# A change to a kernel

A Trainium2 kernel in raw Bass. Each change is traced through the code before it is run; then its result is given, and at the end why.

## The inputs

From the reference program:

~~~python
D_MODEL = 1024
BATCH = 1
SEQ = 512
DEPTH = 2
MLA_HEADS = 8
QK_NOPE_DIM = 64
QK_ROPE_DIM = 32
V_HEAD_DIM = 64
Q_LORA_RANK = 384
KV_LORA_RANK = 256
ROPE_THETA = 10000.0
Q_BLOCK = 128
MLA_WIDTH = MLA_HEADS * V_HEAD_DIM
POOL_WINDOWS = (2, 4, 8, 16)
POOL_GROUP_DIM = 64
POOL_WIDTH = len(POOL_WINDOWS) * POOL_GROUP_DIM
SG_HEADS = 4
SG_HEAD_DIM = 64
SG_WIDTH = SG_HEADS * SG_HEAD_DIM
SG_CHUNK = 128
D_MIX = MLA_WIDTH + POOL_WIDTH + SG_WIDTH
IN_COLS = Q_LORA_RANK + KV_LORA_RANK + QK_ROPE_DIM + POOL_WIDTH + 2 * SG_WIDTH
D_FF = -(-(8 * D_MODEL) // (3 * 256)) * 256
EPS = 1e-6
GRID_W = 64
CTX_LEN = 256
N_EVEN = (DEPTH + 1) // 2
N_ODD = DEPTH // 2
H_A = 4
DK_A = 128
DV_A = 128
H_B = 4
DK_B = 64
DV_B = 128
CONV_W = 3
CHUNK = 32
MIX_W = H_A * DV_A + H_B * DV_B
N_HEADS_C = 8
N_KV_C = 2
GROUP_C = N_HEADS_C // N_KV_C
HEAD_DIM = 128
AXIS_DIM = HEAD_DIM // 2
D_QKV_C = (N_HEADS_C + 2 * N_KV_C) * HEAD_DIM
D_FF_2 = ((8 * D_MODEL // 3 + 255) // 256) * 256
def setup_inputs(seed=0):
    out = dict(first_inputs(seed))
    for name, value in second_inputs(seed + 1).items():
        if name != "x":
            out[name + "_2"] = value
    return out
def setup_inputs(seed=0):
    import zlib
    import numpy as np
    out = dict(_drawn_inputs(seed))
    spreads = {}
    factors = {'q_norm': 8.0,
     'kv_norm': 6.834,
     'norm_g_2': 2.742,
     'hgrn_lb_2': 4.798,
     'ab_out_g_2': 8.0,
     'attn_qk_g_2': 8.0}
    for name, (base, spread) in spreads.items():
        noise = np.random.default_rng([zlib.crc32(name.encode()), seed]).standard_normal(out[name].shape)
        drawn = base * np.exp(spread * noise) if base else spread * noise
        out[name] = __import__('jax').numpy.asarray(drawn.astype(out[name].dtype))
    for name, factor in factors.items():
        out[name] = (out[name] * factor).astype(out[name].dtype)
    return out
~~~

## The kernel

This version passes the check below. Parts that the changes do not touch are left out, as marked.

~~~python
from contextlib import ExitStack, contextmanager
import numpy as np
import concourse.bass as bass
from concourse import mybir
F32 = mybir.dt.float32
F32R = mybir.dt.float32r
I32 = mybir.dt.int32
ALU = mybir.AluOpType
ACT = mybir.ActivationFunctionType
AX = mybir.AxisListType
P = 128
T = 512
TC = 256
D = 1024
KD = D // P
# ... lines 16 to 21 left out
J_SCALE = P ** -0.5
F = 2816
FT = F // P
QUARTERS = (6, 6, 6, 4)
# ... lines 26 to 31 stand in the diff
class Tally:
    def __init__(self, known):
        self.known, self.n, self.marks, self.bodies, self.loop = known, {}, {}, {}, {}
    def did(self, engine, *names):
# ... lines 36 to 76 left out
    cols = {}
# ... lines 78 to 131 left out
def build(nc, a, out, scratch, known):
# ... lines 133 to 135 left out
    with ctx:
# ... lines 137 to 143 left out
        cursor = [lowest]
        def keep(name, shape, dtype=F32):
            t = place(name, shape, dtype, cursor[0])
            cursor[0] += (size(shape) + 31) // 32 * 32
            return t
        def lay(start, *wanted):
            made = []
            for name, shape, dtype in wanted:
                made.append(place(name, shape, dtype, start))
                start += (size(shape) + 63) // 64 * 64
            return (*made, start)
# ... lines 155 to 162 stand in the diff
        ncol, eps = keep("ncol", [P, 40]), keep("eps", [P, 1])
        ident, ones = keep("ident", [P, P]), keep("ones", [P, P])
        g_mix, g_ffn = keep("g_mix", [P, DEPTH, KD]), keep("g_ffn", [P, DEPTH, KD])
        g_q, g_kv = keep("g_q", [P, DEPTH, QL // P]), keep("g_kv", [P, DEPTH, KVL // P])
        g_pool, g_final = keep("g_pool", [P, DEPTH, 2]), keep("g_final", [P, KD])
        rope_cols = keep("rope_cols", [P, 4])
        mod, ada_b = keep("mod", [P, DEPTH, 6 * KD, 2]), keep("ada_b", [P, DEPTH, 6 * KD, 2])
        cvec = keep("cvec", [P, KD, 2])
        g_n = keep("g_n", [P, DEPTH, 4, KD])
        mcols = keep("mcols", [P, 4, 4, KD])
        lbe, lbs, lb, lb1 = keep("lbe", [P, 2, 3, HA]), keep("lbs", [P, 2, HA]), keep("lb", [P, 2, HA]), keep("lb1", [P, 2, HA])
        lbn = keep("lbn", [P, 2, HA])
        squared_x = keep("squared_x", [P, 2, 4])
        conv, g_ab, g_qk, gate_b = keep("conv", [P, 3, 4]), keep("g_ab", [P, KD]), keep("g_qk", [P, 2]), keep("gate_b", [16, 1])
# ... lines 177 to 183 stand in the diff
        edges = pool_edge[:, 2:34].rearrange("p (k e t) -> p k e t", k=2, e=2)
        krope, end = lay(stage, ("krope", [P, T], F32))
        ug, vg, end = lay(end, ("ug", [P, 2, T], F32), ("vg", [P, 4, SGW], F32))
# ... lines 187 to 190 left out
        vtok, _ = lay(end, ("vtok", [P, 4, NH * VD], F32))
        pm, pt0, send = lay(vend, ("pm", [P, 4, T], F32), ("pt0", [P, 4, T], F32))
        pt1, _ = lay(latents, ("pt1", [P, 4, T], F32))
        pt = (pt0, pt1)
        prow, vstage = lay(vend, ("prow", [P, 2, T + 2 * PAD], F32))
        pw, pd, vr, _ = lay(vstage, ("pw", [P, 2, T + 2 * PAD], F32), ("pd", [P, 2, T], F32), ("vr", [P, 16], F32))
        vsq, _ = lay(vstage, ("vsq", [P, 4 * SGW], F32))
        qT, kend = lay(send, ("qT", [P, NH, T], F32))
        kT, end1 = lay(kend, ("kT", [P, NH, T], F32))
        posi, posf, posn, _ = lay(send, ("posi", [P, T], I32), ("posf", [P, T], F32), ("posn", [P, T], F32))
        smx, _ = lay(end1, ("smx", [P, 4, 4], F32))
        FH, FL, silu, _ = lay(stage, ("FH", [P, QUARTERS[0], T], F32R), ("FL", [P, QUARTERS[0], T], F32R), ("silu", [P, 2, T], F32))
        w_s, w_sT, w_p, sgrow, _ = lay(stage + 76 * 1024, ("w_s", [P, 4, P], F32), ("w_sT", [P, 4, P], F32),
                                       ("w_p", [P, 2, P], F32), ("sgrow", [P, SGW], F32))
        kc, vc, carryA, carryB, lasting = lay(arena, ("kc", [P, 2, TC], F32), ("vc", [P, 2, 2 * P], F32),
                                              ("carryA", [P, 2, HA, P], F32), ("carryB", [P, 2, 2, 2 * P], F32))
        run32, run128, see, hide, place_, gates, lasting2 = lay(
            lasting, ("run32", [P, T], F32), ("run128", [P, T], F32), ("see", [P, 2, P], F32), ("hide", [P, 2, P], F32),
            ("place", [P, 8, P], F32), ("gates", [P, P], F32))
        place_r, _ = lay(lasting2 - size([P, P]) - size([P, 8, P]), ("place_r", [P, 8, P], F32R))
        silu1, _ = lay(arena, ("silu1", [P, 2, T], F32))
        FH1, FL1, ctxend = lay(lasting2, ("FH1", [P, QUARTERS[0], T], F32R), ("FL1", [P, QUARTERS[0], T], F32R))
        cH, cL, ctxT1, _ = lay(lasting2, ("cH", [P, KD, TC], F32R), ("cL", [P, KD, TC], F32R), ("ctxT1", [P, KD, TC], F32))
        ctxin2, _ = lay(lasting2, ("ctxin2", [P, 2, D], F32))
        ctxin, _ = lay(stage + 76 * 1024, ("ctxin", [P, 2, D], F32))
# ... lines 216 to 218 left out
        class Latent:
            def __init__(self):
# ... lines 221 to 228 left out
                part = lasting2 + 3 * size([P, HA, N])
                whole = part + 2 * size([P, HA, N])
# ... lines 231 to 233 left out
                self.last, self.part = last, part
                self.five_at = last - size([P, 5, N])
                row = size([P, N])
                self.both = [lay(part + k * row, fr(x, N))[0] for k, x in ((0, "rb_both"), (1, "wi_both"))]
# ... lines 238 to 252 left out
                assert e <= part
# ... lines 254 to 257 left out
        class Pass:
            def __init__(self, n, N, start):
                self.n, self.N = n, N
                f = lambda name, *shape: (f"{n}_{name}", [P, *shape], F32)
                fr = lambda name, *shape: (f"{n}_{name}", [P, *shape], F32R)
                self.FH, self.FL, self.silu, e = lay(start, fr("FH", QUARTERS[0], N), fr("FL", QUARTERS[0], N), f("silu", 2, N))
                self.y2, _ = lay(adaend, f("y2", KD, N))
                assert e <= adaend
        class ContextPass:
            def __init__(self):
# ... lines 268 to 277 left out
                part = ctxend + 3 * size([P, HA, N])
                cs1, self.st1, _ = lay(part, f("cs1", N // P + 1, 2 * P), f("st1", N))
                self.ob, _ = lay(part + size([P, HA, N]), f("ob", HA, N))
# ... lines 281 to 296 left out
                self.kH, self.kL, e = lay(arena + size([P, 2, TC]) + size([P, 2, 2 * P]), fr("kH", KD, N), fr("kL", KD, N))
                assert e <= lasting2
        PT_ = Latent()
        PC = ContextPass()
        gained, _ = lay(ctxend + 24 * 1024, ("gained", [P, 4, T], F32))
        ctxT, _ = lay(PT_.part, ("ctxT", [P, KD, TC], F32))
        ra_wk, rb_em, _ = lay(arena, ("ra_wk", [P, T], F32), ("rb_em", [P, T], F32))
# ... lines 304 to 311 left out
        j_kl, j_vl, j_qc, j_pm, j_ptj, cos2, sin2, swap2, jcol, j_end = lay(
            lasting, ("kl", [P, 2, T], F32), ("vl", [P, 4, 2 * P], F32), ("qc", [P, NH, T], F32), ("pj", [P, 4, T + TC], F32),
            ("ptj", [P, 2, T + TC], F32), ("cos2", [P, T], F32), ("sin2", [P, T], F32), ("swap2", [P, P], F32), ("jcol", [P, 4, 8], F32))
        j_y, j_tail = lay(j_end, ("j_y", [P, KD, T], F32))
        j_qH, _ = lay(j_end, ("j_qH", [P, NH, T], F32R))
        j_kH, c_kH, _ = lay(j_tail, ("j_kH", [P, 2, T], F32R), ("c_kH", [P, 2, TC], F32R))
        c_kL, _ = lay(arena, ("c_kL", [P, 2, TC], F32R))
        j_kL, _ = lay(lasting, ("j_kL", [P, 2, T], F32R))
        j_qL, _ = lay(lasting + size([P, 2, T]) + size([P, 4, 2 * P]), ("j_qL", [P, NH, T], F32R))
# ... lines 321 to 327 stand in the diff
        G = [ctx.enter_context(nc.psum_tensor(f"G{i}", [P, 512], F32)) for i in range(4)]
        pairs = [ctx.enter_context(nc.psum_tensor(name, [P, 1024], F32)) for name in ("SS", "MM")]
        S, M = ([pair[:, 512 * i:512 * i + 512] for i in range(2)] for pair in pairs)
        JOINT = [pair[:, T - TC:T + T] for pair in pairs]
        IN_BANKS = {"b0.n1", "b0.n2", "b1.n1", "t.n1", "t.n2", "m.n1", "m.n2"}
        def scaled_rows(n, temp, k, cols):
# ... lines 334 to 343 left out
        raw_loaded = [[sem(f"raw_loaded{b}_{part}") for part in range(2)] for b in range(2)]
        weights_hi, weights_lo = sem("weights_hi"), sem("weights_lo")
# ... lines 346 to 353 left out
        def halves(name):
            return [(f"{name}.{part}{q}", n if part == "gu" else n // 3 * 2 if n == 6 else 2, SLOT if part == "gu" or n == 4 else 2 * n * P)
                    for q, n in enumerate(QUARTERS) for part in ("gu", "dn")]
        def columns_of(p):
            return [(f"{p}.ab", 12, SLOT), (f"{p}.ab12", 1, KD * P), (f"{p}.ab13", 4, SLOT)]
        first, size_of = {}, []
        names = []
        for l in range(DEPTH):
            names += [(f"b{l}.in", 6, SLOT), (f"b{l}.uq", 2, 1536), (f"b{l}.ukv", 1, SLOT), (f"b{l}.o", 4, SLOT)]
# ... lines 363 to 365 left out
        names += [("c.o", 4, SLOT), *columns_of("t"), *halves("c"), ("t.o", 4, SLOT)]
        latent = halves("t")
        names += [*latent[:-1], ("k.kv", 2, SLOT), latent[-1]]
        names += [("m.qkv", 6, SLOT), ("m.o", 4, SLOT)]
        names += halves("m")
        for name, n, cols in names:
# ... lines 372 to 381 left out
        def come(c, part):
            return 16 * sum(n[part] for n in pieces_of[c % 2:c + 1:2])
# ... lines 384 to 392 left out
                    half_of[first[f"{name}.gu{q}"] + j] = len(half_of)
            flush[name, len(places) - 1] = len(half_of) // 2 - 2
        modulations = [(0, b, (0, 1)) for b in range(12)] + [(1, b, (0,)) for b in range(4, 12)] + [(1, b, (0, 1)) for b in range(4)]
# ... lines 396 to 401 stand in the diff
        TURNS = 2 + 2 * DEPTH
        POOLING = 1 + DEPTH
        SIDES = 4 + 1 + 2 + 1
        block = ctx.enter_context(nc.Block())
        passes = {"c": (0, 0, 1), "t": (1, 0, 0), "k": (2, 1, 1), "m": (3, 1, 0)}
        def shift(p, part):
            _, l, v = passes[p]
            return lambda k: mod[:, l, part * KD + k, v:v + 1]
# ... lines 410 to 418 left out
        def _(sp):
            def load(c, pieces):
                assert len(pieces) == sum(pieces_of[c])
                n = pieces_of[c][0]
                for part, some in enumerate((pieces[:n], pieces[n:])):
                    if c >= 2:
                        sp.wait_ge(weights_lo, 2 * (c - 2) + (1 if part == 0 and cut_of[c] <= cut_of[c - 2] else 2))
                    for dst, src in some:
                        sp.dma_start(dst, src).then_inc(raw_loaded[c % 2][part], 16)
            def columns(c, w, c0, cols=2 * P):
                view = slot(c, KD, cols)(raw)
                src = w[:, bass.ds(c0, cols)].rearrange("(k p) m -> p k m", p=P)
                return [(view[:, 2 * q:2 * q + 2, :], src[:, 2 * q:2 * q + 2, :]) for q in range(4)]
# ... lines 432 to 442 left out
            def key_value_weights():
                for n in range(2):
                    c = first["k.kv"] + n
                    load(c, columns(c, a["attn_w_qkv_2"][0], D + n * 2 * P))
            inserted = {("t", 3): key_value_weights}
            def feed_forward(n, w_g, g0, w_u, u0, w_d):
                for q, count in enumerate(QUARTERS):
                    for j in range(count):
                        t = first_tile[q] + j
                        c = first[f"{n}.gu{q}"] + j
                        view = raw[c % 2][:, :].rearrange("p (t k m) -> p t k m", t=2, k=KD)
                        pieces = []
                        for s, (w, at0) in enumerate(((w_g, g0), (w_u, u0))):
                            src = w[:, at0 + t * P:at0 + t * P + P].rearrange("(k p) m -> p k m", p=P)
                            pieces += [(view[:, s, 4 * i:4 * i + 4, :], src[:, 4 * i:4 * i + 4, :]) for i in range(2)]
# ... lines 458 to 461 left out
                    for c in range(first[f"{n}.dn{q}"], first[f"{n}.dn{q}"] + (4 if count == 6 else 2)):
                        cols = size_of[c] // count
                        o = (c - first[f"{n}.dn{q}"]) * cols
                        view = slot(c, count, cols)(raw)
                        src = w_d[first_tile[q] * P:first_tile[q + 1] * P, o:o + cols].rearrange("(k p) m -> p k m", p=P)
                        cuts = [count * i // 4 for i in range(5)]
                        load(c, [(view[:, cuts[i]:cuts[i + 1], :], src[:, cuts[i]:cuts[i + 1], :]) for i in range(4)])
# ... lines 469 to 501 left out
            def first_block_weights(l):
# ... lines 503 to 508 left out
                view = raw[(c + 2) % 2][:, :].rearrange("p (t k m) -> p t k m", t=2, k=KD)
                rows = w.rearrange("(k p) m -> p k m", p=P)
                r0 = QL + KVL
                load(c + 2, [(view[:, 0], rows[:, :, r0 - P:r0]), (view[:, 1, :, 0:96], rows[:, :, r0 - 64:r0 + 32]),
                             (view[:, 1, :, 96:112], rows[:, :, r0 + 16:r0 + 32]),
                             (view[:, 1, :, 112:128], rows[:, :, r0:r0 + 16])])
# ... lines 515 to 518 left out
                for n in range(2):
                    c = first[f"b{l}.uq"] + n
                    view = raw[c % 2][:, 0:1536].rearrange("p (k h m) -> p k h m", k=3, h=4)
                    src = a["w_uq"][l].rearrange("(k p) (h m) -> p k h m", p=P, h=NH)[:, :, 4 * n:4 * n + 4, :]
                    load(c, [(view[:, k, :, d:d + m], src[:, k, :, s0:s0 + m])
                             for k in range(3) for d, s0, m in ((0, 0, QK), (96, 80, 16), (112, 64, 16))])
                c = first[f"b{l}.ukv"]
                view = raw[c % 2][:, :].rearrange("p (t k h m) -> p t k h m", t=2, k=2, h=NH)
                src = a["w_ukv"][l].rearrange("(k p) (h t m) -> p t k h m", p=P, h=NH, t=2)
                load(c, [(view[:, t, k], src[:, t, k]) for t in range(2) for k in range(2)])
# ... lines 529 to 533 left out
            def column_weights(p):
# ... lines 535 to 538 left out
                view = slot(c + 12, KD, P)(raw)
                rows = w.rearrange("(k p) m -> p k m", p=P)
                load(c + 12, [(view[:, 4 * q:4 * q + 4, d:d + m], rows[:, 4 * q:4 * q + 4, s0:s0 + m])
# ... lines 542 to 565 left out
            for t in range(4):
                sp.wait_ge(dve_done, at("dve", f"out.{t}1"))
                sp.dma_start(out[0, t * P:t * P + P, :], xtok[:, t, :]).then_inc(stored, 16)
            sp.wait_ge(stored, 16 * 4)
        @block.gpsimd
        def _(pool):
# ... lines 572 to 592 left out
                for g in range(2):
                    pool.dma_start(b_s[32 * g:32 * g + 1, :, :], a["b_s"][l:l + 1].rearrange("o (k g) p -> o g k p", g=2)[:, g]).then_inc(sides_loaded, 16)
                pool.dma_start(sgrow[:, :], a["sg_norm"][l:l + 1, :].broadcast_to([P, SGW])).then_inc(sides_loaded, 16)
            def low_parts(c0, c1):
# ... lines 597 to 603 stand in the diff
            pool.dma_start(rope_cols[:, :], a["tables"][:, c0:c0 + n]).then_inc(turns_loaded, 16)
            pool.dma_start(posi[:, :], a["positions"][0:1, :].broadcast_to([P, T])).then_inc(turns_loaded, 16)
            for dst, name in ((g_q, "q_norm"), (g_kv, "kv_norm")):
                for l in range(DEPTH):
# ... lines 608 to 646 left out
        def _(act):
# ... lines 648 to 650 left out
            def hi(c):
                if c >= CHUNKS:
                    return
                assert c == hi_made[0], (c, hi_made)
                hi_made[0] += 1
                if c >= 2:
# ... lines 657 to 663 stand in the diff
                    act.wait_ge(pe_done, at("pe", f"{n}.sq{k - 2}"))
                elif stats_before[0]:
                    act.wait_ge(pe_done, at("pe", stats_before[0]))
                nc.scalar.activation(sq[:, k % 2, 0:src.shape[-1]], src, ACT.Square).then_inc(act_done, did("act", f"{n}.sq{k}"))
            stats_before = [None]
            def root(n, count, width, bank=M[0]):
                if n == "m.n1":
                    act.wait_ge(pe_done, at("pe", f"{n}.sq{KD - 1}"))
                    nc.scalar.activation(rstd[0:1, :], M[0][0:1, :], ACT.Copy).then_inc(act_done, did("act", f"{n}.row"))
# ... lines 673 to 678 left out
            def root_of_fresh(n):
                act.wait_ge(dve_done, at("dve", f"{n}.n2.var"))
                nc.scalar.activation(ncol[:, 12:16], squared_x[:, int(n == "m"), :], ACT.Sqrt, bias=eps[:, 0:1], scale=1.0 / D)\
# ... lines 682 to 700 left out
            def rounded(n, K, H, free, cols=T, shift=None, k0=0, temp=ht, late=None, late_at=None, then=None):
                for k in range(k0, K):
# ... lines 703 to 709 left out
                    else:
                        nc.scalar.activation(H[:, k, 0:cols], scaled_rows(n, temp, k, cols), ACT.Copy).then_inc(act_done, did("act", f"{n}.H{k}"))
# ... lines 712 to 735 left out
            def first_mixing(l):
# ... lines 737 to 746 left out
                for k in range(3):
# ... lines 748 to 750 left out
                    nc.scalar.activation(latq[:, k, :], G[k][:, :], ACT.Copy).then_inc(act_done, did("act", f"{n}.latq{k}"))
# ... lines 752 to 754 left out
                nc.scalar.activation(latkv[:, 0, :], G[3][:, :], ACT.Copy).then_inc(act_done, did("act", f"{n}.latkv0"))
                hi(c + 3)
                act.wait_ge(pe_done, at("pe", f"{n}.kv1"))
                nc.scalar.activation(latkv[:, 1, :], G[0][:, :], ACT.Copy).then_inc(act_done, did("act", f"{n}.latkv1"))
                def lat_fresh(k):
                    act.wait_ge(act_done, at("act", f"{n}.latkv1"))
                def pool_rows(k):
                    act.wait_ge(pe_done, at("pe", f"{n}.p{k}"))
                    nc.scalar.activation(prow[:, k, PAD:PAD + T], G[2 + k][:, :], ACT.Copy).then_inc(act_done, did("act", f"{n}.prow{k}"))
# ... lines 764 to 789 left out
                nc.scalar.activation(w_sT[:, :, :].rearrange("p g q -> p (g q)"), G[2][:, :], ACT.Copy).then_inc(act_done, did("act", f"{n}.wsT"))
# ... lines 791 to 795 left out
                for h in range(NH):
                    act.wait_ge(pe_done, at("pe", f"{n}.qh{h}"))
                    nc.scalar.activation(qT[0:NOPE, h, :], G[(h + 3) % 4][0:NOPE, :], ACT.Copy).then_inc(act_done, did("act", f"{n}.qn{h}"))
# ... lines 799 to 802 left out
                for h in range(NH):
# ... lines 804 to 808 left out
                    nc.scalar.activation(kT[0:NOPE, h, :], G[(h // 2 + 3) % 4][r:r + 64, :], ACT.Copy).then_inc(act_done, did("act", f"{n}.kn{h}"))
# ... lines 810 to 815 left out
                def token_values(k):
                    act.wait_ge(pe_done, at("pe", f"{n}.vt{k}"))
                    nc.scalar.activation(vtok[:, k, :], G[k][:, :], ACT.Copy).then_inc(act_done, did("act", f"{n}.vt{k}"))
# ... lines 819 to 832 left out
            def turned_context(half):
                for i in range(2):
                    act.wait_ge(pe_done, at("pe", f"ctx.{half}"))
                    dst = (ctxT1 if half < 2 else ctxT)[:, 4 * half % 8 + 2 * i:4 * half % 8 + 2 * i + 2, :]
                    nc.scalar.activation(dst.rearrange("p k t -> p (k t)"), S[i][:, :], ACT.Copy)\
                        .then_inc(act_done, did("act", f"ctx.{2 * half + i}"))
            def context_columns(x_fresh):
                ps, N, c = PC, TC, first["c.ab"]
                norm = lambda k0, k1: rounded("b1.n2", k1, hH, f"b1.o{KD - 1}", k0=k0)
                def evict(dst, name, j, func=ACT.Copy, **kw):
# ... lines 843 to 856 left out
                root("c.n1", N // P, D)
# ... lines 858 to 869 left out
                root("b1.n2", T // P, D)
# ... lines 871 to 902 left out
            def context_recurrence():
# ... lines 904 to 923 left out
                for z in range(2 * HA):
# ... lines 925 to 928 left out
                    nc.scalar.activation(sq[:, 1, 0:N], S[0][:, 0:N], ACT.Copy).then_inc(act_done, did("act", f"{m}.kt"))
# ... lines 930 to 935 left out
                nc.scalar.activation(ps.ktb[:, :, :].rearrange("p k t -> p (k t)"), S[1][:, :], ACT.Copy).then_inc(act_done, did("act", "c.ktb"))
# ... lines 937 to 949 left out
                for name, dst, src in zip(("rb", "wi", "em"), ps.both, (rb, wi, em)):
                    nc.scalar.activation(dst[0:64, :], src, ACT.Copy).then_inc(act_done, did("act", f"c.{name}.H"))
# ... lines 952 to 976 left out
                for k in range(KD):
# ... lines 978 to 980 left out
                    nc.scalar.activation(hH[:, k, 0:N], ht[:, k % 2, 0:N], ACT.Copy).then_inc(act_done, did("act", f"c.m.H{k}"))
# ... lines 982 to 990 left out
            def final_roots():
                root("fin", T // P, D)
                act.wait_ge(dve_done, at("dve", "t.n1.kept"))
                nc.scalar.activation(ncol[:, 12:16], ncol[:, 12:16], ACT.Sqrt, bias=eps[:, 0:1], scale=1.0 / D).then_inc(act_done, did("act", "t.n1.root"))
                root_before[0] = "t.n1.bc"
            def joint_high(q):
                h, i = divmod(q, 4)
                act.wait_ge(pe_done, at("pe", f"m.pv{q}"))
                nc.scalar.activation(hH[:, h, i * P:i * P + P], G[2 * (q % 2) + 1][:, TC:TC + P], ACT.Copy).then_inc(act_done, did("act", f"m.oH{q}"))
            def spread(n, s):
# ... lines 1001 to 1004 left out
                nc.scalar.activation(pt[h % 2][:, :, i * P:i * P + P], turned_bank(i)[:, :].rearrange("p (k t) -> p k t", k=4), ACT.Copy)\
                    .then_inc(act_done, did("act", f"{n}.ptA{s}"))
            def high_out(n, h):
                r = 64 * (h % 2)
                act.wait_ge(pe_done, at("pe", f"{n}.pv{h}"))
                nc.scalar.activation(hH[r:r + 64, h // 2, :], G[3][r:r + 64, :], ACT.Copy).then_inc(act_done, did("act", f"{n}.aH{h}"))
# ... lines 1011 to 1014 left out
            for t in range(4):
# ... lines 1016 to 1021 left out
                if t == 3:
                    act.wait_ge(act_done, here())
                    nc.scalar.activation(rstd[:, 4:8], rstd[:, 0:4], ACT.Sqrt, bias=eps[:, 0:1], scale=1.0 / D).then_inc(act_done, did("act", "b0.n1.root"))
                act.wait_ge(pe_done, at("pe", f"x.{t}"))
                nc.scalar.activation(xT[:, 0:4, t * P:t * P + P], G[2 * (t % 2)][:, :].rearrange("p (k t) -> p k t", k=4), ACT.Copy)\
# ... lines 1027 to 1051 left out
            def latent_columns():
                ps, n = PT_, "t"
                c = first["t.ab"]
                def evict(dst, name, j, bank, func=ACT.Copy, **kw):
# ... lines 1056 to 1064 left out
                root("c.y1", TC // P, D)
# ... lines 1066 to 1074 left out
                root("c.n2", TC // P, D)
# ... lines 1076 to 1135 left out
            def latent_recurrence():
# ... lines 1137 to 1152 left out
                def keys(u):
# ... lines 1154 to 1156 left out
                    nc.scalar.activation(rstd[:, 0:TC], G[2][:, 0:TC], ACT.Copy).then_inc(act_done, did("act", f"t.A{u}.kt"))
# ... lines 1158 to 1169 left out
                for k, bank in enumerate((M[0], M[1])):
                    act.wait_ge(pe_done, at("pe", f"t.ktb{k}"))
                    nc.scalar.activation(ps.ktb[:, k, :], bank[:, :], ACT.Copy).then_inc(act_done, did("act", f"t.ktb{k}"))
                act.wait_ge(pe_done, at("pe", f"t.A{UNITS - 1}.o"))
                for name, dst in zip(("rb", "wi"), ps.both):
                    nc.scalar.activation(dst[0:64, :], held[name], ACT.Copy).then_inc(act_done, did("act", f"t.{name}.H"))
# ... lines 1176 to 1202 left out
            def high_head(k):
# ... lines 1204 to 1207 left out
                nc.scalar.activation(hH[:, k, :], gate, ACT.Copy).then_inc(act_done, did("act", f"t.m.H{k}"))
# ... lines 1209 to 1244 left out
            def key_values():
# ... lines 1246 to 1265 left out
                for g in range(2):
                    act.wait_ge(pe_done, at("pe", "k.k1"))
                    nc.scalar.activation(kc[:, g, :], S[0][:, g * TC:g * TC + TC], ACT.Copy).then_inc(act_done, did("act", f"k.k{g}"))
                hi(c + 3)
                for k in range(TC // P):
                    act.wait_ge(pe_done, at("pe", "k.v1"))
                    nc.scalar.activation(vc[:, k, :], S[1][:, k * 2 * P:k * 2 * P + 2 * P], ACT.Copy).then_inc(act_done, did("act", f"k.v{k}"))
# ... lines 1273 to 1279 left out
            def projected(n, y, N, K, after=()):
                c = first[f"{n}.o"]
                for k in range(K):
                    act.wait_ge(pe_done, at("pe", f"{n}.o{k}"))
                    nc.scalar.activation(y[:, k, :], out_bank(n, k)[:, 0:N], ACT.Copy).then_inc(act_done, did("act", f"{n}.y{k}"))
# ... lines 1285 to 1330 left out
            def head(j):
# ... lines 1332 to 1335 left out
                nc.scalar.activation(turned(g), G[j % 4][:, :], ACT.Copy).then_inc(act_done, did("act", f"m.h{g}"))
# ... lines 1337 to 1344 left out
            def head_high(g):
                act.wait_ge(dve_done, at("dve", f"m.rot{g}"))
                nc.scalar.activation(in_parts(g)[0], turned(g), ACT.Copy).then_inc(act_done, did("act", f"m.gH{g}"))
            for g in range(2):
                act.wait_ge(dve_done, at("dve", f"k.kn{g}"))
                nc.scalar.activation(c_kH[:, g, :], kc[:, g, :], ACT.Copy).then_inc(act_done, did("act", f"m.cH{g}"))
# ... lines 1351 to 1371 left out
            for k in range(4):
                act.wait_ge(pe_done, at("pe", f"m.v{k}"))
                nc.scalar.activation(j_vl[:, k, :], G[(k + 2) % 4][:, 0:2 * P], ACT.Copy).then_inc(act_done, did("act", f"m.v{k}"))
            hi(c + 7)
            stats_before[0] = f"m.p{NH // 2}.sum"
            for s in range(4 * NH + 4):
# ... lines 1378 to 1381 left out
                if 3 <= s <= 4 * NH + 2:
# ... lines 1383 to 1386 left out
                    nc.scalar.activation(j_ptj[:, q % 2, 0:T], G[2 * (q % 2)][:, :], ACT.Copy).then_inc(act_done, did("act", f"m.pt{q}"))
# ... lines 1388 to 1397 left out
        def _(dve):
# ... lines 1399 to 1445 left out
            def parted(k, n, N=T):
# ... lines 1447 to 1449 left out
                V.tensor_tensor(hL[:, k, 0:N], ht[:, k % 2, 0:N], hH[:, k, 0:N].bitcast(F32), ALU.subtract).then_inc(dve_done, did("dve", f"{n}.mL{k}"))
# ... lines 1451 to 1480 left out
            def feed_forward(n, total, N=T, FH=FH, FL=FL, silu=silu, fresh=False, between=iter(()), last=None):
                for q, count in enumerate(QUARTERS):
                    for j in range(count):
# ... lines 1484 to 1491 left out
                        V.tensor_tensor(FL[:, j, :], up, FH[:, j, :].bitcast(F32), ALU.subtract).then_inc(dve_done, did("dve", f"{n}.FL{t}"))
# ... lines 1493 to 1517 left out
            def first_mixing(l):
# ... lines 1519 to 1581 left out
                V.tensor_reduce(vr[:, :], vsq[:, :].rearrange("p (a m) -> p a m", m=64), AX.X, ALU.add).then_inc(dve_done, did("dve", f"{n}.vsum"))
# ... lines 1583 to 1619 left out
                def largest(s):
                    dve.wait_ge(pe_done, at("pe", f"{n}.sc{s}"))
                    dve.wait_ge(dve_done, here())
                    V.tensor_reduce(smx[:, s % 4, 0:1], SCORES[s % 4][:, :], AX.X, ALU.max).then_inc(dve_done, did("dve", f"{n}.mx{s}"))
# ... lines 1624 to 1642 left out
            def bounds_low():
# ... lines 1644 to 1648 left out
                for r in range(3):
                    V.tensor_tensor(lbe[:, :, r, :], lbe[:, :, r, :], lbs[:, :, :], ALU.subtract).then_inc(dve_done, did("dve", "lb.x"))
# ... lines 1651 to 1689 left out
            def joint_low(q):
# ... lines 1691 to 1693 left out
                V.tensor_tensor(hL[:, h, cut], G[2 * (q % 2) + 1][:, TC:TC + P], hH[:, h, cut].bitcast(F32), ALU.subtract).then_inc(dve_done, did("dve", f"m.oL{q}"))
# ... lines 1695 to 1704 left out
            def columns(p, parts):
                i, l, v = passes[p]
                dve.wait_ge(dve_done, here())
                for r in parts:
                    part = (1, 2, 4, 5)[r]
# ... lines 1710 to 1753 left out
            def context_recurrence():
# ... lines 1755 to 1880 left out
                low, ss = rstd[:, 0:N], sq[:, 1, N:2 * N]
# ... lines 1882 to 1910 left out
                def out_b(z):
# ... lines 1912 to 1925 left out
                    else:
                        own(V.tensor_tensor(low, M[0][:, 0:N], low, ALU.mult), f"{m}.oo")
                        dve.wait_ge(dve_done, here())
                        own(V.tensor_tensor(ps.ob[:, h, :], ps.ob[:, h, :], low, ALU.add), f"{m}.o")
# ... lines 1930 to 1957 left out
                def rest(k):
                    dve.wait_ge(act_done, at("act", f"c.m.H{k}"))
                    own(V.tensor_tensor(hL[:, k, 0:N], ht[:, k % 2, 0:N], hH[:, k, 0:N].bitcast(F32), ALU.subtract), f"m.L{k}")
# ... lines 1961 to 2036 left out
            def fresh_normed(n, y, x):
# ... lines 2038 to 2041 left out
                def rest(k):
                    dve.wait_ge(act_done, at("act", f"{n}.n2.H{k}"))
                    V.scalar_tensor_tensor(hL[:, k, :], scaled_rows(f"{n}.n2", ht, k, T), sh(k), hH[:, k, :].bitcast(F32), ALU.add, ALU.subtract)\
# ... lines 2045 to 2073 left out
            def second_half(ps, x, p, y1, between=iter(())):
# ... lines 2075 to 2078 left out
                if n == "m":
                    added_sums("m.y2")
                    roots("m.y2")
                    for t in range(4):
                        for half in range(2):
                            dve.wait_ge(pe_done, at("pe", f"out.{t}{half}"))
                            dve.wait_ge(dve_done, here())
                            o = xtok[:, t, half * 512:half * 512 + 512]
# ... lines 2087 to 2132 left out
            def gate_rows():
# ... lines 2134 to 2142 left out
                own(V.scalar_tensor_tensor(lf, lf, 0.0, e, ALU.min, ALU.subtract), "lf")
# ... lines 2144 to 2150 left out
                own(V.tensor_tensor(ra, ig, bl, ALU.subtract), "ra")
                own(V.tensor_tensor(rb, bl, mrow, ALU.subtract), "rb")
# ... lines 2153 to 2165 left out
            def context_feed_forward(between):
                ps, total = PC, PC.y2
                for q, count in enumerate(QUARTERS):
                    for j in range(count):
# ... lines 2170 to 2176 left out
                        V.tensor_tensor(ps.FL[:, j, :], up, ps.FH[:, j, :].bitcast(F32), ALU.subtract).then_inc(dve_done, did("dve", f"c.FL{t}"))
# ... lines 2178 to 2191 left out
            def latent_recurrence():
# ... lines 2193 to 2200 left out
                def decays(u):
# ... lines 2202 to 2213 left out
                    own(V.tensor_tensor(mids[:, o:o + nch], b3[:, :, last], b3[:, :, mid], ALU.subtract), f"A{u}.mid")
                    own(V.tensor_tensor(inchunks(e1), b3, b3[:, :, mid:mid + 1].broadcast_to([P, nch, CHUNK]), ALU.subtract), f"A{u}.x0")
# ... lines 2216 to 2270 left out
                for name, dst in zip(("rb", "wi"), ps.both):
                    dve.wait_ge(act_done, at("act", f"t.{name}.H"))
                    own(V.tensor_tensor(dst[64:128, :], held[name], dst[0:64, :].bitcast(F32), ALU.subtract), f"{name}.L")
# ... lines 2274 to 2309 left out
                def sums_b(u):
# ... lines 2311 to 2314 left out
                    own(V.scalar_tensor_tensor(dcol, bank[:, :, P], -1.0, ps.colE[:, 2 * half:2 * half + 2, 32 * d + h], ALU.mult, ALU.max), f"B{u}.low")
# ... lines 2316 to 2359 left out
            def low_head(k):
                gate = PT_.ga[:, k, :] if k < HA else PT_.gb[:, k - HA, :]
                dve.wait_ge(act_done, at("act", f"t.m.H{k}"))
                own(V.tensor_tensor(hL[:, k, :], gate, hH[:, k, :].bitcast(F32), ALU.subtract), f"m.L{k}")
# ... lines 2364 to 2451 left out
            def head_low(g):
                high, low = in_parts(g)
                dve.wait_ge(act_done, at("act", f"m.gH{g}"))
                dve.wait_ge(dve_done, here())
                V.tensor_tensor(low, turned(g), high.bitcast(F32), ALU.subtract).then_inc(dve_done, did("dve", f"m.gL{g}"))
            for g in range(2):
                dve.wait_ge(act_done, at("act", f"m.cH{g}"))
                V.tensor_tensor(c_kL[:, g, :], kc[:, g, :], c_kH[:, g, :].bitcast(F32), ALU.subtract).then_inc(dve_done, did("dve", f"m.cL{g}"))
# ... lines 2460 to 2476 left out
            for s in range(4 * NH + 4):
# ... lines 2478 to 2485 left out
                if s < 4 * NH:
# ... lines 2487 to 2489 left out
                    V.tensor_reduce(col[:, 2:3], JOINT[s % 2][:, :], AX.X, ALU.max).then_inc(dve_done, did("dve", f"m.mx{s}"))
# ... lines 2491 to 2505 left out
            second_half(PM, xT, "m", j_y, last_gains())
        @block.tensor
        def _(pe):
# ... lines 2509 to 2513 left out
                        last = mm(dst, x, y, start=(k == 0 and j == 0), stop=(k == K - 1 and j == 2))
                return last
            def streamed(c, groups, joint=False):
# ... lines 2517 to 2529 stand in the diff
                    keep_busy(n, 8)
                order = HEAD_ORDER if n == "t.m" else range(K)
                for k in order:
                    came(n, k)
                    for i, (dst, left, right, mark) in enumerate(groups):
                        (lh, ll), (rh, rl) = left(k), right(k)
                        for j, (x, y) in enumerate(((lh, rh), (lh, rl), (ll, rh))):
                            last = mm(dst, x, y, start=(k == order[0] and j == 0 and not (joint and i)), stop=(k == K - 1 and j == 2 and not (joint and i == 0)))
# ... lines 2538 to 2541 left out
            def came(n, k):
                if n == "b0.n1" and k == KD // 2:
                    pe.wait_ge(weights_lo, 2)
                if n == "t.m" and k == HEAD_ORDER[1]:
                    turned_head(HA - 1)
# ... lines 2547 to 2553 stand in the diff
                pe.wait_ge(weights_lo, 2 * c + 2)
            stats_before = [None]
            AWAKE = {"b0.n1", "b0.n2", "b1.n1", "t.y1", "t.n2", "t.y2", "m.n1", "m.y1", "m.n2", "m.y2"}
# ... lines 2557 to 2627 left out
            def sums(p):
# ... lines 2629 to 2631 left out
                _, _, vs, _, part = piece(p)
# ... lines 2633 to 2636 left out
                for b in range(4):
                    for v in range(nv):
                        last = mm((M[1], S[1])[p % 2][:, nv * b + v:nv * b + v + 1], part[:, p % 2, v, b * P:b * P + P], ones[:, 0:1], start=True, stop=True)
                last.then_inc(pe_done, did("pe", f"ada.sum{p}"))
            def feed_forward(n, N=T, FH=FH, FL=FL, freed=(), between=iter(())):
                X = features(hH, hL, N)
# ... lines 2643 to 2648 left out
                for q, count in enumerate(QUARTERS):
                    for j in range(count):
                        t = first_tile[q] + j
                        c = first[f"{n}.gu{q}"] + j
                        groups = [(G[2 * (t % 2) + s][:, 0:N], KD, side(s), X, f"{n}.{g}{t}") for s, g in enumerate(("gate", "up"))]
                        free_banks()
                        if t == 0:
                            chunk(c)
                            opening(f"{n}.n2", KD, [(dst, weights_of(c, view), X, mark) for dst, _, view, _, mark in groups])
# ... lines 2658 to 2682 left out
                        next(between, None)
                for _ in between:
                    pass
# ... lines 2686 to 2705 stand in the diff
                pe.wait_ge(dve_done, at("dve", f"{n}.L{K - 1}"))
            def first_mixing(l):
                n = f"b{l}"
# ... lines 2709 to 2713 left out
                X = features(hH, hL)
                def project(c, b, bank, name, view=None):
                    three(bank[:, :], KD, weights_of(c, view or blocks(2 * P)(b)), X).then_inc(pe_done, did("pe", f"{n}.{name}"))
# ... lines 2717 to 2720 left out
                opening(f"{n}.n1", KD, [(G[b][:, :], weights_of(c, blocks(2 * P)(b)), X, f"{n}.q{b}") for b in range(2)])
# ... lines 2722 to 2768 left out
                def queries(h0, h1):
                    for h in range(h0, h1):
# ... lines 2771 to 2778 left out
                        view = lambda w, k: w[:, 0:1536].rearrange("p (k h m) -> p k h m", k=3, h=4)[:, k, h % 4, :]
                        three(G[(h + 3) % 4][:, :], 3, weights_of(c, view), features(cqH, cqL)).then_inc(pe_done, did("pe", f"{n}.qh{h}"))
# ... lines 2781 to 2828 left out
            def out_first(n, b, ks):
                view = blocks(2 * P)(b)
                c = first[f"{n}.o"]
                for k in ks:
                    for j, (x, y) in enumerate(((WH, hH), (WH, hL), (WL, hH))):
                        last = mm(G[b][:, :], view(x[c % 2], k), y[:, k, :], start=(k == 0 and j == 0), stop=(k == NH // 2 - 1 and j == 2))
# ... lines 2835 to 2905 left out
            def columns(ps, H, L, opened, order, after):
                n, N, nsc = ps.n, ps.N, ps.sc
                c = first[f"{n}.ab"]
                X = features(H, L, N)
# ... lines 2910 to 2927 left out
                def pair(j, name, reader, j0):
                    groups = []
                    for b in range(2):
                        free()
                        groups.append((G[len(order) % 4][:, 0:N], KD, blocks(2 * P)(b), X, f"{n}.{name}{j0 + b}"))
                        order.append((reader[0], f"{n}.{reader[1]}{j0 + b}"))
                    if j == 0:
                        chunk(c)
                        opening(opened, KD, [(dst, weights_of(c, view), X, mark) for dst, _, view, _, mark in groups])
# ... lines 2937 to 2952 left out
                three(S[0][:, 0:N], KD, weights_of(c + 12, blocks(P)(0)), X).then_inc(pe_done, did("pe", f"{n}.bg"))
# ... lines 2954 to 3105 left out
            def context_feed_forward(between):
                X = features(PC.nH, PC.nL, TC)
# ... lines 3108 to 3116 left out
                for q, count in enumerate(QUARTERS):
                    for j in range(count):
# ... lines 3119 to 3121 left out
                        groups = [(bank[:, s * TC:s * TC + TC], KD, side(s), X, f"c.{g}{t}") for s, g in enumerate(("gate", "up"))]
                        free_bank()
                        if t == 0:
                            chunk(c)
                            opening("c.n2", KD, [(dst, weights_of(c, view), X, mark) for dst, _, view, _, mark in groups], joint=True)
                        else:
                            streamed(c, groups, joint=True)
# ... lines 3129 to 3132 left out
                    for k in range(0, KD, 2):
# ... lines 3134 to 3137 left out
                        lowered(c, [(bank[:, s * TC:s * TC + TC], cols, o + s * P, f"c.dn{q}.{k + s}") for s in range(2)], count,
                                FX, [f"c.FL{first_tile[q + 1] - i}" for i in (2, 1)] if k == 0 else None, joint=True)
# ... lines 3140 to 3289 left out
            def key_values():
# ... lines 3291 to 3303 left out
                X = features(PC.kH, PC.kL, TC)
                ready("k.n1", KD)
                chunk(c)
                for g in range(2):
                    three(S[0][:, g * TC:g * TC + TC], KD, weights_of(c, blocks(2 * P)(g)), X).then_inc(pe_done, did("pe", f"k.k{g}"))
# ... lines 3309 to 3330 left out
            def last_out(n, c):
                k, view = KD - 1, blocks(2 * P)(1)
# ... lines 3333 to 3489 left out
            def joint_out(b, ks):
                co = first["m.o"]
                view = blocks(2 * P)(b)
# ... lines 3493 to 3568 left out
    _, known = program(({}, {}))
# ... lines 3570 to 3572 left out
~~~

## The check

Each version is built for the chip and then run in the instruction-level simulator with its race detector on. The run must end, and the outputs must be finite and agree with the reference within bounds. A version can fail by a data race, a semaphore race, a deadlock, NaN or inf, wrong values, a read of memory that it has not written, or a refusal by the build. The simulator fills memory that was never written with NaN and refuses most reads of bytes that still belong to an earlier tile.

## Change 1, to the kernel above

~~~diff
--- before.py
+++ after.py
@@ -26,6 +26,7 @@
 SLOT = 2048
 PIECES = 4
 PAD = 16
+APART = 32
 CHUNK = 32
 HA = 4
 DKB = 64
@@ -155,8 +156,8 @@
         xT = keep("xT", [P, KD, T])
         hH, hL = keep("hH", [P, KD, T], F32R), keep("hL", [P, KD, T], F32R)
         raw = [keep(f"raw{s}", [P, SLOT]) for s in range(2)]
-        WH = [keep(f"WH{s}", [P, SLOT], F32R) for s in range(2)]
-        WL = [keep(f"WL{s}", [P, SLOT], F32R) for s in range(2)]
+        WH = [keep(f"WH{s}", [P, SLOT + APART], F32R) for s in range(2)]
+        WL = [keep(f"WL{s}", [P, SLOT + APART // (1 + s)], F32R) for s in range(2)]
         sq = keep("sq", [P, 2, T])
         ht = keep("ht", [P, 2, T])
         rstd = keep("rstd", [P, T])
@@ -177,7 +178,7 @@
         mlast = keep("mlast", [64, 1])
         dec = keep("dec", [P, 2, 4])
         mids, steps = keep("mids", [P, 2, T // CHUNK + 2]), keep("steps", [P, 4, TC // CHUNK])
-        arena = (cursor[0] + 63) // 64 * 64
+        arena = (cursor[0] + 127) // 128 * 128
         trig, stage = lay(arena + size([P, 2, T]), ("trig", [P, T], F32))
         pool_edge, bsel, b_s, w_n, e = lay(arena, ("pool_edge", [P, 34], F32), ("bsel", [33, P], F32), ("b_s", [33, 2, P], F32), ("w_n", [P, 2, P], F32))
         assert e <= arena + size([P, 2, T])
@@ -321,7 +322,7 @@
         five_rows = {"t": lay(PT_.five_at, ("t_five", [P, 5, T], F32))[0],
                      "m": lay(j_tail + size([P, 2, T]) + size([P, 2, TC]), ("m_five", [P, 5, T], F32))[0]}
         in_parts = lambda g: (j_qH[:, g, :], j_qL[:, g, :]) if g < NH else (j_kH[:, g - NH, :], j_kL[:, g - NH, :])
-        PM = Pass("m", T, lasting)
+        PM = Pass("m", T, lasting + 128)
         xin, _ = lay(latents, ("xin", [P, 4, D], F32))
         xtok, _ = lay(lasting + 28 * 1024, ("xtok", [P, 4, D], F32))
         gdiag, _ = lay(arena, ("gdiag", [P, KD, P], F32))
@@ -396,6 +397,11 @@
         assert len(half_of) == 2 * len(modulations)
         def piece(p):
             return (*modulations[p], (adaw0, adaw1), acc)
+        beside = {first[name] + i for name, n, _ in names if name[0] in "ck" for i in range(n)}
+        def high(c):
+            return WH[c % 2][:, APART // 2:APART // 2 + SLOT] if c in beside else WH[c % 2][:, 0:SLOT]
+        def low(c):
+            return WL[c % 2][:, APART // 2:APART // 2 + SLOT] if c in beside else WL[c % 2][:, 0:SLOT]
         def slot(c, k, cols):
             return lambda t: t[c % 2][:, 0:k * cols].rearrange("p (k m) -> p k m", k=k)
         CONSTS = DEPTH + 1 + 2 + 6 * DEPTH + 6 + 3 + 3
@@ -597,7 +603,7 @@
                 for c in range(c0, c1):
                     for part, cut in enumerate(parts(c)):
                         pool.wait_ge(weights_hi, 2 * c + part + 1)
-                        nc.gpsimd.tensor_tensor(WL[c % 2][:, cut], raw[c % 2][:, cut], WH[c % 2][:, cut].bitcast(F32), ALU.subtract)\
+                        nc.gpsimd.tensor_tensor(low(c)[:, cut], raw[c % 2][:, cut], high(c)[:, cut].bitcast(F32), ALU.subtract)\
                             .then_inc(weights_lo, 1)
             sides(0)
             c0, n = a["at"]["rope_cols"]
@@ -657,7 +663,7 @@
                     act.wait_ge(pe_done, at("pe", f"used.{c - 2}"))
                 for part, cut in enumerate(parts(c)):
                     act.wait_ge(raw_loaded[c % 2][part], come(c, part))
-                    nc.scalar.activation(WH[c % 2][:, cut], raw[c % 2][:, cut], ACT.Copy).then_inc(weights_hi, 1)
+                    nc.scalar.activation(high(c)[:, cut], raw[c % 2][:, cut], ACT.Copy).then_inc(weights_hi, 1)
             def square(n, k, src, fresh):
                 fresh(k)
                 if k >= 2:
@@ -2517,13 +2523,13 @@
                 pe.wait_ge(weights_hi, 2 * c + 2)
                 for i, (dst, K, view, X, mark) in enumerate(groups):
                     for k in range(K):
-                        high, low = X(k)
-                        mm(dst, view(WH[c % 2], k), high, start=(k == 0 and not (joint and i)), stop=False)
-                        mm(dst, view(WH[c % 2], k), low, start=False, stop=False)
+                        xh, xl = X(k)
+                        mm(dst, view(high(c), k), xh, start=(k == 0 and not (joint and i)), stop=False)
+                        mm(dst, view(high(c), k), xl, start=False, stop=False)
                 pe.wait_ge(weights_lo, 2 * c + 2)
                 for i, (dst, K, view, X, mark) in enumerate(groups):
                     for k in range(K):
-                        last = mm(dst, view(WL[c % 2], k), X(k)[0], start=False, stop=(k == K - 1 and not (joint and i == 0)))
+                        last = mm(dst, view(low(c), k), X(k)[0], start=False, stop=(k == K - 1 and not (joint and i == 0)))
                     last.then_inc(pe_done, did("pe", mark))
             def opening(n, K, groups, joint=False):
                 if n not in ("t.n2", "m.n2"):
@@ -2547,7 +2553,7 @@
                 pe.wait_ge(act_done, at("act", f"{n}.H{k}"))
                 pe.wait_ge(dve_done, at("dve", f"{n}.L{k}"))
             def weights_of(c, view):
-                return lambda k: (view(WH[c % 2], k), view(WL[c % 2], k))
+                return lambda k: (view(high(c), k), view(low(c), k))
             def features(H, L, cols=T):
                 return lambda k: (H[:, k, 0:cols], L[:, k, 0:cols])
             def chunk(c):
@@ -2686,20 +2692,20 @@
                 for engine, name in (*freed[-2], *freed[-1]):
                     pe.wait_ge(dve_done, at(engine, name))
             def lowered(c, outs, count, X, lows, joint=False):
-                part = lambda w, k, cols, o: w[c % 2][:, k * cols + o:k * cols + o + P]
+                part = lambda w, k, cols, o: w[:, k * cols + o:k * cols + o + P]
                 pe.wait_ge(weights_hi, 2 * c + 2)
                 for ks in (range(count - 2), range(count - 2, count - 1), range(count - 1, count)):
                     if lows and ks[0] >= count - 2:
                         pe.wait_ge(dve_done, at("dve", lows[ks[0] - count]))
                     for i, (dst, cols, o, mark) in enumerate(outs):
                         for k in ks:
-                            high, low = X(k)
-                            mm(dst, part(WH, k, cols, o), high, start=(k == 0 and not (joint and i)), stop=False)
-                            mm(dst, part(WH, k, cols, o), low, start=False, stop=False)
+                            xh, xl = X(k)
+                            mm(dst, part(high(c), k, cols, o), xh, start=(k == 0 and not (joint and i)), stop=False)
+                            mm(dst, part(high(c), k, cols, o), xl, start=False, stop=False)
                 pe.wait_ge(weights_lo, 2 * c + 2)
                 for i, (dst, cols, o, mark) in enumerate(outs):
                     for k in range(count):
-                        last = mm(dst, part(WL, k, cols, o), X(k)[0], start=False, stop=(k == count - 1 and not (joint and i == 0)))
+                        last = mm(dst, part(low(c), k, cols, o), X(k)[0], start=False, stop=(k == count - 1 and not (joint and i == 0)))
                     last.then_inc(pe_done, did("pe", mark))
             def ready(n, K):
                 pe.wait_ge(act_done, at("act", f"{n}.H{K - 1}"))
~~~

### Trace

1. Hunks in order.
   - `APART = 32` is a new constant.
   - `WH[s]` grows to 2080 columns. `WL[0]` grows to 2080 and `WL[1]` to 2064.
   - The `arena` rounding goes from 64 to 128 bytes.
   - `PM` starts at `lasting + 128`.
   - `beside`, `high(c)` and `low(c)` are new. Chunks whose names begin with c or k use columns 16:2064, the others 0:2048.
   - GpSimd `low_parts` and ScalarE `hi` write through the helpers.
   - `streamed`, `weights_of` and `lowered` read through them, and the old locals `high, low` become `xh, xl`.
   - No semaphore, PSUM bank or start/stop flag changes.

2. Are the slices inside their tensors? `APART // 2` is 16, so the shifted slice is 16:2064. `WH[0]` and `WH[1]` have 2080 columns. `WL[0]` has 2048 + 32 // 1 = 2080. `WL[1]` has 2048 + 32 // 2 = 2064, so an odd shifted chunk ends exactly at its last column. All four cases are in bounds. The shift is 64 bytes and the elements have 4 bytes, so the SBUF page's element alignment rule is met.

3. Is `beside` filled from complete data? It walks `names` after the loop `for name, n, cols in names:`. The same `first` is read below at `half_of[first[f"{name}.gu{q}"] + j]`. First letters c and k cover `c.ab`, `c.ab12`, `c.ab13`, `c.o`, the `c.gu` and `c.dn` chunks and `k.kv`. Names beginning b, t and m stay at column 0. The comprehension has its own scope, so it overwrites no outer `name` or `n`. The engine bodies run after the helpers exist.

4. Do writer and reader agree on a chunk? Take an even c in `c.ab`. ScalarE writes `high(c)[:, cut]`, which for a cut starting at 0 is physical column 16 onward. GpSimd reads `raw[c % 2][:, cut]` and `high(c)[:, cut]`, and writes `low(c)[:, cut]`. TensorE reads `view(high(c), k)` and `view(low(c), k)` through `weights_of`. All three derive the offset from the same c. For `c.ab12`, of size 1024, `blocks(P)(0)` with KD = 8 stays in logical columns 0:1024. For an odd `b0.in` chunk, everyone uses 0:2048.

5. The down chunks go through `lowered`. `part` used to index `w[c % 2]` and now takes the already selected slice. All three calls pass `high(c)` or `low(c)`. With count 6 and `cols` 2 * n * P / 6 = 256, the last read is 5 * 256 + 128 + 128 = 1536, the chunk size. With count 4, `cols` is 512 and the last read ends at 3 * 512 + 3 * 128 + 128 = 2048. Both lie inside the slice, and both are written by `hi` over `parts(c)`.

6. `streamed` calls `high(c)` where `high` used to be a local. Had an assignment to `high` remained there, the call would meet an unbound or wrong object. The diff renames it to `xh, xl` in `streamed` and `lowered`. Printed leftovers are `low, ss = rstd[:, 0:N], ...` and `high, low = in_parts(g)`. Both are inside VectorE helper functions, and VectorE never calls the new helpers. No printed assignment at the ScalarE, GpSimd or TensorE level shadows them.

7. Which readers still index the tensors directly? `out_first` has `for j, (x, y) in enumerate(((WH, hH), (WH, hL), (WL, hH)))` and `view(x[c % 2], k)`. With a c or k name it would read 16 columns early. Its operand is `y[:, k, :]` at full T = 512 into `G[b][:, :]`, and its stop is at `NH // 2 - 1` = 3, the last attention feature written by `high_out`. The context pass has N = 256 and fills only `hH[:, k, 0:N]`. This is therefore the b0/b1 projection, whose chunks sit at column 0. The bodies of `last_out`, `joint_out` and `blocks` are left out. `joint_out` names `first["m.o"]`, also unshifted.

8. `out_first` passes the whole handle (2080 columns, 2064 for `WL[1]`) where helpers now pass a 2048-column slice. A view that regrouped `w[:, :]` would see another row length. The body of `blocks` is omitted, so this is not decided here. The printed uq view slices `w[:, 0:1536]` first, and weights passed through `weights_of` arrive with 2048 columns either way.

9. Can a shifted chunk race its neighbour in the slot? Chunk c at 16:2064 overlaps chunk c - 2 at 0:2048 with different cuts, so part-wise ordering would not be enough. `hi(c)` waits for `used.{c - 2}` before either part, so all TensorE reads of c - 2 are complete. That chunk's use required `weights_lo` at 2(c - 2) + 2, so both GpSimd parts of c - 2 had also finished reading WH. GpSimd writes WL for c only after `weights_hi` reaches 2c + part + 1, which is after that same wait. The order covers the whole slot, at any offset. The raw loads keep their old extents and waits.

10. Placement of the arena. The tensors grow by 128 + 128 + 128 + 64 = 448 bytes. The kept tensors now sum to 113632 bytes above `lowest`, rounding to 113664. The old 113184 rounded to 113216 if `lowest` is a multiple of 64. Arena tensors thus move together by 448 bytes and keep their mutual overlaps. The farthest printed ends are `ctxin` at arena + 92160 and `m_five` at arena + 92800, or 206464 above `lowest`. That is about 6,400 bytes below the about 208 KiB that the SBUF page leaves usable. `lowest` and some lay chains are omitted, so the whole total cannot be formed.

11. `PM` is the one relative move. FH takes 12288, FL 12288 and silu 4096, so silu now ends at `lasting + 28800`. `xtok` starts at `lasting + 28672`, a new overlap of 128 bytes: the end of `silu[:, 1]` with the start of `xtok[:, 0]`. ScalarE's last silu write precedes VectorE's FL product. VectorE writes `xtok` only after `pe_done` for `out.00` and after `dve.wait_ge(dve_done, here())`, and the out transposes follow the complete second half. No silu access remains then. Nothing reads those xtok columns before VectorE writes them, as far as the printed lines show.

12. The other end of that move: FL now reaches 128 bytes into `pj`, which starts at lasting + 24576, and silu already lay inside it. The m feed-forward needs `m.n2`, which follows every attention product, so `pj` is dead by then. `assert e <= adaend` now needs 128 bytes more. The value of `adaend` is in omitted lines, so its slack is unseen.

13. Weighing. No printed line gives a race, a wrong column, an unwritten read or an illegal operand. What remains is unseen: the slack at `adaend`, the total space, and any direct WH reader for c or k chunks in omitted lines. The riskiest new access is the ScalarE write of a shifted chunk over columns of its unshifted predecessor, closed by `act.wait_ge(pe_done, at("pe", f"used.{c - 2}"))`. The forecast is that this version passes.

Verdict before the run: it passes the check (chance of passing: 80 in 100).

### Result

The version read memory that it had not written, or went out of bounds.

~~~text
RuntimeError: Attempt to read data for sbuf tensor xtok_252 (id: 209) accessed memory that's potentially conflicting with
  - m_silu_249 (line 144, 
~~~

## Trying a fix

The message, cut after "line 144, ", refuses a read of xtok_252 (id 209) over bytes it still holds for m_silu_249. The 144 is a source line listed for silu. From `lasting`, FH and FL take 12288 bytes each and silu 4096. `PM = Pass("m", T, lasting + 128)` therefore ends silu at 28800, while `xtok` stays at 28 * 1024 = 28672. Before the change they met exactly. Step 11 counted those 128 bytes, but its order of accesses did not satisfy the check. A repair must make the ranges disjoint. Moving `xtok` up would end it at 45184, inside `sin2`, which begins at 45056, with `adaend` unseen. The weight columns do not depend on `PM`, so only its start goes back. This also removes FL's overlap with `pj`.

~~~diff
--- before.py
+++ after.py
@@ -323,5 +323,5 @@
                      "m": lay(j_tail + size([P, 2, T]) + size([P, 2, TC]), ("m_five", [P, 5, T], F32))[0]}
         in_parts = lambda g: (j_qH[:, g, :], j_qL[:, g, :]) if g < NH else (j_kH[:, g - NH, :], j_kL[:, g - NH, :])
-        PM = Pass("m", T, lasting + 128)
+        PM = Pass("m", T, lasting)
         xin, _ = lay(latents, ("xin", [P, 4, D], F32))
         xtok, _ = lay(lasting + 28 * 1024, ("xtok", [P, 4, D], F32))
~~~

With `PM` at `lasting`, silu ends at 28672, where `xtok` begins, and the arena tensors regain the relative places of the passing kernel. No space is added, and the shifted weight columns and 128-byte rounding remain. The refused read concerns the output tensor, so most of the kernel had likely run. A wrong-valued direct reader of shifted weights in left-out lines could still show in the final comparison, but a pass is expected. Chance of passing: 88 in 100.

The patched version passed the check.

The pass bears out that ending `silu` where `xtok` begins removes the refusal, and the check finds no other fault in the patched version. The patch also takes away FL's overlap with `pj`, so the pass does not show whether that overlap alone would have been refused. The patched version was not run on a chip. The patch cures the fault and gives up the 128-byte start of `PM`. The shifted weight columns stay. "A repair must make the ranges disjoint" is too strong: `xtok` shares bytes with `pj` in the passing kernel.

## Why change 1 failed

The deciding rule is the checker's, from the message and the stated check: a read is refused where bytes still belong to an earlier tile. The first kernel was protected because the two tensors touched without sharing a byte. Why those bytes belonged to `silu` at that read is not shown.

Harm on a chip is not settled: the writing instruction is left out.

The trace in hindsight. Step 11 went wrong. It found the exact pair and the right arithmetic, "a new overlap of 128 bytes", then closed it by liveness: "No silu access remains then." That addressed a race. The check also refuses a read of bytes that still belong to an earlier tile, and the absence of a later silu access does not settle that separate rule. "Nothing reads those xtok columns before VectorE writes them" was asserted as well, although the instruction that fills `o` is not printed.

The printed constant gave a warning: `28 * 1024` in `xtok` was silu's end, and the change moved one side of that boundary only. Step 13 then ranked a well-ordered weight slot as the riskiest access and dropped the new overlap, whose two placing lines are printed; its forecast of a pass was wrong. The patched version keeps that slot's shift and order, and passes.

The 448-byte growth and the kept sum of 113632 bytes in step 10 recount correctly. The arena's move by 448 bytes does not follow from the step's condition that `lowest` is a multiple of 64: if `lowest` is 64 above a multiple of 128, the 128-byte rounding makes the move 512 bytes.

To carry over. When a change shifts one hand-placed SBUF tensor, recompute both of its ends against every tensor whose bytes it may now share, above all those placed by a literal offset. Treat a new shared byte range as a possible ownership refusal even where the accesses look ordered.
